# A change to a kernel

A Trainium2 kernel in Tile. Each change is traced through the code before it is run; then its result is given, and at the end why.

## The inputs

From the reference program:

~~~python
D_MODEL = 1024
BATCH = 1
SEQ = 1024
DEPTH = 1
N_MEM = 256
EPS = 1e-6
MIX_WIDTH = D_MODEL
ATTN_WIDTH = MIX_WIDTH // 2
ATTN_HEAD_DIM = 64
ATTN_Q_HEADS = ATTN_WIDTH // ATTN_HEAD_DIM
ATTN_KV_HEADS = ATTN_Q_HEADS // 4
ATTN_KV_WIDTH = ATTN_KV_HEADS * ATTN_HEAD_DIM
WINDOW = 128
BLOCK = 128
HGRN_WIDTH = MIX_WIDTH - ATTN_WIDTH
HGRN_VAL_DIM = 128
HGRN_HEADS = HGRN_WIDTH // HGRN_VAL_DIM
HGRN_KEY_DIM = 128
HGRN_FDIM = HGRN_HEADS * HGRN_KEY_DIM
CHUNK = 64
IN_SPLITS = (ATTN_WIDTH, ATTN_KV_WIDTH, ATTN_KV_WIDTH, HGRN_FDIM, HGRN_FDIM, HGRN_WIDTH, HGRN_WIDTH)
IN_PROJ_WIDTH = sum(IN_SPLITS)
CA_HEADS = 4
CA_HEAD_DIM = D_MODEL // CA_HEADS
CA_WIDTH = CA_HEADS * CA_HEAD_DIM
D_FF = 2816
CONV_WIDTH = 3
kernel_name = "hybrid_swa_sink_hgrn2_memxattn_convffn"
_first_inputs = setup_inputs
_narrow_inputs = setup_inputs
~~~

The reference program's inputs, by name, type and shape:

~~~text
x: float32 [1, 1024, 1024]
mem: float32 [1, 256, 1024]
mix_pre_norm: float32 [1, 1024]
w_in: float32 [1, 1024, 2816]
attn_sinks: float32 [1, 8]
hgrn_lb_logits: float32 [2, 512]
hgrn_out_norm: float32 [1, 128]
w_out: float32 [1, 1024, 1024]
mix_post_norm: float32 [1, 1024]
ca_pre_norm: float32 [1, 1024]
mem_norm: float32 [1, 1024]
ca_wq: float32 [1, 1024, 1024]
ca_wk: float32 [1, 1024, 1024]
ca_wv: float32 [1, 1024, 1024]
ca_wo: float32 [1, 1024, 1024]
ca_post_norm: float32 [1, 1024]
ffn_pre_norm: float32 [1, 1024]
ffn_w_up: float32 [1, 1024, 5632]
ffn_conv_w: float32 [1, 3, 5632]
ffn_conv_b: float32 [1, 5632]
ffn_w_down: float32 [1, 2816, 1024]
ffn_post_norm: float32 [1, 1024]
~~~

## The kernel

This version passes the check below.

~~~python
from contextlib import ExitStack
import numpy as np
import concourse.bass as bass
import concourse.tile as tile
from concourse import mybir
from concourse._compat import with_exitstack
F32 = mybir.dt.float32
F32R = mybir.dt.float32r
U8 = mybir.dt.uint8
AF = mybir.ActivationFunctionType
ALU = mybir.AluOpType
AX = mybir.AxisListType
PSUM = bass.MemoryType.PSUM
DRAM = bass.MemoryType.DRAM
P = 128
T = 1024
D = 1024
NM = 256
NB = T // P
KD = D // P
DFF = 2816
NF = DFF // P
EPS = 1e-6
NEG = -1e30
LEVELS = (1, 2, 4, 8, 16)
C_QA, C_KA, C_VA, C_QH, C_FH, C_IH, C_GH = 0, 512, 640, 768, 1280, 1792, 2304
@with_exitstack
def tile_layer(ctx: ExitStack, tc: tile.TileContext, a: dict, out: bass.AP):
    nc = tc.nc
    pe, act, dve, pool, sp = nc.tensor, nc.scalar, nc.vector, nc.gpsimd, nc.sync
    cpool = ctx.enter_context(tc.tile_pool(name="cpool", bufs=1))
    up = ctx.enter_context(tc.tile_pool(name="up", bufs=43))
    hs = ctx.enter_context(tc.tile_pool(name="hs", bufs=3))
    hh = ctx.enter_context(tc.tile_pool(name="hh", bufs=3))
    st = ctx.enter_context(tc.tile_pool(name="st", bufs=4))
    pj_pool = ctx.enter_context(tc.tile_pool(name="pj", bufs=2, space=PSUM))
    sm_pool = ctx.enter_context(tc.tile_pool(name="sm", bufs=4, space=PSUM))
    dram = ctx.enter_context(tc.tile_pool(name="dram", bufs=1, space=DRAM))
    count = [0]
    def nm(s):
        count[0] += 1
        return f"{s}_{count[0]}"
    def U(s, shape=(P, 1024), dt=F32):
        return up.tile(list(shape), dt, tag="u", name=nm(s))
    def HS(s, shape=(P, 1024), dt=F32):
        return hs.tile(list(shape), dt, tag="hs", name=nm(s))
    def HH(s, shape=(P, 1024), dt=F32):
        return hh.tile(list(shape), dt, tag="hh", name=nm(s))
    def ST(s, n):
        return st.tile([P, n], F32, tag=f"{s}{n}", name=nm(s))
    def PJ(s, shape=(P, 1024)):
        return pj_pool.tile(list(shape), F32, tag="pj", name=nm(s))
    def SM(s, shape=(P, 512)):
        return sm_pool.tile(list(shape), F32, tag="sm", name=nm(s))
    def split(src, hi, lo, eng=dve):
        act.copy(hi, src)
        eng.tensor_tensor(lo, src, hi.bitcast(F32), op=ALU.subtract)
    def split_u(src, s, shape=(P, 1024), eng=dve):
        hi, lo = U(s + "h", shape, F32R), U(s + "l", shape, F32R)
        split(src, hi, lo, eng)
        return hi, lo
    def rstd(ss, n=1, eps=EPS):
        r = ST("rstd", n)
        pool.tensor_scalar(r, ss, eps, None, op0=ALU.add)
        pool.tensor_tensor(r, r, mhalf[:, :n], op=ALU.pow)
        return r
    def mean_sq(src, junk):
        ss = ST("ss", 1)
        act.activation(junk, src, AF.Square, scale=1.0 / 32, accum_out=ss)
        return ss
    def bcast_row(v, s, alloc):
        t = alloc(s)
        sp.dma_start(t, v.rearrange("(a n) -> a n", a=1).to_broadcast([P, D]))
        return t
    late = tc.keep_in_program_order
    ident = cpool.tile([P, P], F32, name="ident")
    dve.memset(ident, 0.0)
    pool.affine_select(out=ident, in_=ident, compare_op=ALU.not_equal, fill=1.0,
                       base=0, pattern=[[-1, P]], channel_multiplier=1)
    mhalf = cpool.tile([P, 8], F32, name="mhalf")
    dve.memset(mhalf, -0.5)
    def load_x(tb, alloc):
        t = alloc("x")
        sp.dma_start(t, a["x"][tb * P:(tb + 1) * P, :])
        return t
    def tok_norm(xt, wrow, h):
        r = rstd(mean_sq(xt, h if h is not xt else U("sq")))
        dve.scalar_tensor_tensor(h, xt, r[:, 0:1], wrow, op0=ALU.mult, op1=ALU.mult)
        return h
    def new_half(s):
        return [(U(s + "h", (P, 2, 512), F32R), U(s + "l", (P, 2, 512), F32R)) for _ in range(4)]
    def turn_block(h, dst, b):
        for g in range(2):
            ps = SM("tp", (P, 4, P))
            for i in range(4):
                ft = g * 4 + i
                pe.transpose(ps[:, i, :], h[:, ft * P:(ft + 1) * P], ident)
            for i in range(2):
                hi, lo = dst[2 * g + i]
                c = slice(b * P, (b + 1) * P)
                split(ps[:, 2 * i:2 * i + 2, :], hi[:, :, c], lo[:, :, c])
    w_in, w_out, w_up, w_dn = a["w_in"], a["w_out"], a["ffn_w_up"], a["ffn_w_down"]
    def cols(w, *cs):
        return ("cols", [(w, c, n) for c, n in cs])
    def rows(w, *rs):
        return ("rows", [(w, r, n) for r, n in rs])
    order = [cols(w_in, (C_KA, P)), ("wide", [(w_in, C_VA, P), (w_in, C_IH, P)])]
    for j in range(4):
        order.append(cols(w_in, (C_QA + 64 * j, 64), (C_QA + 256 + 64 * j, 64)))
        if j == 1:
            order.append(("wide", [(w_in, C_IH + P, 2 * P)]))
        if j == 3:
            order.append(cols(w_in, (C_IH + 3 * P, P)))
        order += [cols(w_in, (c + P * j, P)) for c in (C_GH, C_QH, C_FH)]
    order += [cols(a["ca_wk"], (P * i, P)) for i in range(KD)]
    for k in range(KD):
        order.append(cols(a["ca_wv"], (P * k, P)))
        order.append(rows(w_out, (64 * k, 64), (256 + 64 * k, 64)) if k < 4 else rows(w_out, (P * k, P)))
    for h in range(4):
        order += [("wq", (q, h)) for q in range(2)]
    order += [rows(a["ca_wo"], (P * k, P)) for k in range(KD)]
    ups = [[cols(w_up, (P * j, P)), cols(w_up, (DFF + P * j, P))] for j in range(NF)]
    order += ups[0] + ups[1]
    groups = [(g, g + 1) for g in range(0, NF - 4, 2)] + [tuple(range(NF - 4, NF))]
    for i, g in enumerate(groups):
        for j in groups[i + 1] if i + 1 < len(groups) else ():
            order += ups[j]
        order += [rows(w_dn, (P * j, P)) for j in g]
    loaded, ready, taken = [], [], [0]
    def load_next():
        kind, arg = order[len(loaded)]
        if kind == "rows":
            t, o = (HS if arg[0][0] is a["ca_wo"] else U)("w"), 0
            for w, r, n in arg:
                sp.dma_start(t[o:o + n], w[r:r + n, :])
                o += n
        elif kind == "cols":
            t, o = U("w", (P, KD, P)), 0
            for w, c, n in arg:
                sp.dma_start(t[:, :, o:o + n], w[:, c:c + n].rearrange("(k p) n -> p k n", p=P))
                o += n
        elif kind == "wide":
            t = [U("w", (P, 4, 256)) for _ in range(2)]
            for i in range(2):
                o = 0
                for w, c, n in arg:
                    sp.dma_start(t[i][:, :, o:o + n], w[512 * i:512 * i + 512, c:c + n]
                                 .rearrange("(k p) n -> p k n", p=P))
                    o += n
        else:
            q, h = arg
            t = U("w", (P, 4, NM))
            sp.dma_start(t, a["ca_wq"][q * 512:(q + 1) * 512, h * NM:(h + 1) * NM]
                         .rearrange("(k p) n -> p k n", p=P))
        loaded.append(t)
    def ahead(la, sa):
        while len(loaded) < min(taken[0] + la, len(order)):
            load_next()
        while len(ready) < min(taken[0] + sa, len(order)):
            n = len(ready)
            t, (kind, arg) = loaded[n], order[n]
            loaded[n] = None
            if kind == "wide":
                t = [split_u(t[i], "w", (P, 4, 256)) for i in range(2)]
            elif kind != "wq":
                t = split_u(t, "w", (P, KD, P) if kind == "cols" else (P, 1024),
                            pool if arg[0][0] is a["ca_wo"] else dve)
            ready.append(t)
    def weight(la=3, sa=1):
        taken[0] += 1
        ahead(la, 0)
        ahead(0, sa)
        r = ready[taken[0] - 1]
        ready[taken[0] - 1] = None
        return r
    def feat_part(ps, wp, hts, t0, n):
        whi, wlo = wp
        half, c = t0 // 512, t0 % 512
        m = 0
        for k in range(KD):
            hhi, hlo = hts[half][k // 2]
            for l, r in ((whi, hhi), (whi, hlo), (wlo, hhi)):
                pe.matmul(ps[:, t0:t0 + n], l[:, k, :], r[:, k % 2, c:c + n],
                          start=(m == 0), stop=(m == 23))
                m += 1
    def feat(ps, wp, hts):
        whi, wlo = wp
        for k in range(KD):
            for j, (l, sel) in enumerate(((whi, 0), (whi, 1), (wlo, 0))):
                for half in range(2):
                    pe.matmul(ps[:, half * 512:(half + 1) * 512], l[:, k, :],
                              hts[half][k // 2][sel][:, k % 2, :],
                              start=(k == 0 and j == 0), stop=(k == KD - 1 and j == 2))
    def to_tokens(src, s):
        dst = U(s, (P, NB, P))
        ps = PJ("tt", (P, NB, P))
        for b in range(NB):
            pe.transpose(ps[:, b, :], src[:, b * P:(b + 1) * P], ident)
        act.copy(dst, ps)
        return dst
    def wide_block(ps, wp, hts, tb):
        half, c = tb // 4, (tb % 4) * P
        m = 0
        for k in range(KD):
            hhi, hlo = hts[half][k // 2]
            whi, wlo = wp[k // 4]
            for l, r in ((hhi, whi), (hhi, wlo), (hlo, whi)):
                pe.matmul(ps[:, tb % 4, :], l[:, k % 2, c:c + P], r[:, k % 4, :],
                          start=(m == 0), stop=(m == 23))
                m += 1
    hT = [new_half("hT"), new_half("hT")]
    xs = [load_x(0, U)]
    wrow = bcast_row(a["mix_pre_norm"], "wmix", U)
    xs += [load_x(1, U)]
    load_next()
    xs += [load_x(tb, U) for tb in range(2, 4)]
    load_next()
    xs += [load_x(tb, U) for tb in range(4, 8)]
    ps_k = PJ("pk")
    va, vh0 = U("va", (P, NB, P)), U("vh", (P, NB, P))
    for tb in range(2):
        tok_norm(xs[tb], wrow, xs[tb])
    for q in range(4):
        for tb in (2 * q, 2 * q + 1):
            turn_block(xs[tb], hT[tb // 4], tb % 4)
        if q == 0:
            first = [weight(2, 0), weight(3, 0)]
        if q < 3:
            for tb in (2 * q + 2, 2 * q + 3):
                tok_norm(xs[tb], wrow, xs[tb])
        else:
            ahead(3, 1)
        feat_part(ps_k, first[0], hT, q * 256, 256)
        if q % 2 == 0:
            ps_v = PJ("pv", (P, 4, 256))
        for tb in (2 * q, 2 * q + 1):
            wide_block(ps_v, first[1], hT, tb)
        if q % 2 == 1:
            act.copy(va[:, 2 * q - 2:2 * q + 2, :], ps_v[:, :, :P])
            act.copy(vh0[:, 2 * q - 2:2 * q + 2, :], ps_v[:, :, P:])
    pv1 = HH("pv1", (P, 2, P))
    par = cpool.tile([P, 192], F32, name="par")
    late(sp.dma_start(pv1[0:1, 0, :], a["hgrn_out_norm"].rearrange("(r n) -> r n", n=P)))
    late(sp.dma_start(pv1[1:9, 0, :], a["hgrn_lb_logits"].rearrange("l (r n) -> (l r) n", n=P)))
    late(sp.dma_start(pv1[9:53, 0, :], a["ffn_conv_b"].rearrange("(r n) -> r n", n=P)))
    late(sp.dma_start(pv1[53:97, 0, :], a["ffn_conv_w"][0].rearrange("(r n) -> r n", n=P)))
    late(sp.dma_start(pv1[0:44, 1, :], a["ffn_conv_w"][1].rearrange("(r n) -> r n", n=P)))
    late(sp.dma_start(pv1[44:88, 1, :], a["ffn_conv_w"][2].rearrange("(r n) -> r n", n=P)))
    pst = SM("pst")
    pe.transpose(pst[:, 0:97], pv1[:97, 0, :], ident[:97, :97])
    pe.transpose(pst[:, 97:185], pv1[:88, 1, :], ident[:88, :88])
    late(dve.tensor_copy(par[:, :185], pst[:, :185]))
    onw = cpool.tile([P, 1], F32, name="onw")
    dve.tensor_scalar(onw, par[:, 0:1], float(P ** 0.5), None, op0=ALU.mult)
    def conv_b(j):
        return par[:, 9 + j:10 + j]
    def conv_w(i, j):
        c = 53 + 44 * i + j
        return par[:, c:c + 1]
    lbm = cpool.tile([P, 4], F32, name="lbm")
    lb = cpool.tile([P, 4], F32, name="lb")
    omlb = cpool.tile([P, 4], F32, name="omlb")
    ksc = cpool.tile([P, 4], F32, name="ksc")
    e0 = cpool.tile([P, 8], F32, name="e0")
    dve.tensor_tensor(lbm, par[:, 1:5], par[:, 5:9], op=ALU.max)
    dve.tensor_tensor(e0[:, 0:4], par[:, 1:5], lbm, op=ALU.subtract)
    dve.tensor_tensor(e0[:, 4:8], par[:, 5:9], lbm, op=ALU.subtract)
    act.activation(e0, e0, AF.Exp)
    dve.tensor_tensor(lbm, e0[:, 0:4], e0[:, 4:8], op=ALU.add)
    dve.reciprocal(lbm, lbm)
    dve.tensor_tensor(lb, e0[:, 0:4], lbm, op=ALU.mult)
    dve.tensor_tensor(omlb, e0[:, 4:8], lbm, op=ALU.mult)
    dve.tensor_scalar(ksc, omlb, float(P ** -0.5), None, op0=ALU.mult)
    sink = cpool.tile([P, 8], F32, name="sink")
    late(sp.dma_start(sink, a["attn_sinks"].rearrange("(a n) -> a n", a=1).to_broadcast([P, 8])))
    swam = cpool.tile([P, 2 * P], F32, name="swam")
    late(sp.dma_start(swam, a["swa_mask"]))
    lvm = cpool.tile([P, 6, 32], U8, name="lvm")
    lvf = HS("lvf", (P, 6, 32))
    late(sp.dma_start(lvf, a["lev_mask"]))
    late(dve.tensor_copy(lvm, lvf))
    AT = cpool.tile([P, NB, P], F32, name="AT")
    late(pool.memset(AT, 0.0))
    Ad = cpool.tile([P, NB, 32], F32, name="Ad")
    late(pool.memset(Ad, 0.0))
    kah, kal = split_u(ps_k, "ka")
    mT = [None] * 8
    def swa(j, qh, ql):
        for g in range(2):
            s = [HS("s", (P, 2, 2, 2 * P)) for _ in range(2)]
            mx = ST("mx", 8)
            for i in range(2):
                pss = [SM("s", (P, 2, 2 * P)) for _ in range(2)]
                first = g == 0 and i == 0
                for b in range(2):
                    n = g * 4 + 2 * i + b
                    lo = P if n == 0 else 0
                    for m, (l, k) in enumerate(((qh, kah), (qh, kal), (ql, kah))):
                        for h in range(2):
                            r = slice(64 * h, 64 * h + 64)
                            pe.matmul(pss[h][:, b, lo:], l[r, n * P:(n + 1) * P],
                                      k[r, (n - 1) * P + lo:(n + 1) * P],
                                      start=(m == 0), stop=(m == 2))
                if first:
                    pool.memset(s[i][:, 0, :, :P], NEG)
                for h in range(2):
                    if first:
                        parts = ((0, 1, P), (1, 2, 0))
                    else:
                        parts = ((0, 2, 0),)
                    for b0, b1, lo in parts:
                        dve.scalar_tensor_tensor(
                            s[i][:, b0:b1, h, lo:], pss[h][:, b0:b1, lo:], 0.125,
                            swam[:, lo:].rearrange("p (a k) -> p a k", a=1)
                            .to_broadcast([P, b1 - b0, 2 * P - lo]),
                            op0=ALU.mult, op1=ALU.add)
            for i in range(2):
                dve.tensor_reduce(mx[:, 4 * i:4 * i + 4], s[i], axis=AX.X, op=ALU.max)
            sk = sink[:, j:j + 5:4].rearrange("p (a k) -> p a k", a=1).to_broadcast([P, 4, 2])
            mx3 = mx.rearrange("p (a k) -> p a k", k=2)
            dve.tensor_tensor(mx3, mx3, sk, op=ALU.max)
            nmx = ST("nmx", 8)
            dve.tensor_scalar(nmx, mx, -1.0, None, op0=ALU.mult)
            es = ST("es", 8)
            dve.tensor_tensor(es.rearrange("p (a k) -> p a k", k=2), sk,
                              mx3, op=ALU.subtract)
            act.activation(es, es, AF.Exp)
            sm = ST("sum", 8)
            for b in range(4):
                for h in range(2):
                    c = 2 * b + h
                    t = s[b // 2][:, b % 2, h]
                    act.activation(t, t, AF.Exp, bias=nmx[:, c:c + 1], accum_out=sm[:, c:c + 1])
            dve.tensor_tensor(sm, sm, es, op=ALU.add)
            ri = ST("ri", 8)
            dve.reciprocal(ri, sm)
            for b in range(4):
                t = s[b // 2][:, b % 2]
                dve.tensor_tensor(t, t, ri[:, 2 * b:2 * b + 2].rearrange("p (a k) -> p a k", k=1)
                                   .to_broadcast([P, 2, 2 * P]), op=ALU.mult)
            po = SM("po", (P, 4, P))
            for b in range(4):
                n = g * 4 + b
                kbs = (1,) if n == 0 else (0, 1)
                pt = SM("pt", (P, 2, 2, P))
                ptt = HS("ptt", (P, 2, 2, P))
                for h in range(2):
                    for kb in kbs:
                        pe.transpose(pt[:, h, kb, :], s[b // 2][:, b % 2, h, kb * P:(kb + 1) * P], ident)
                act.copy(ptt[:, :, kbs[0]:, :], pt[:, :, kbs[0]:, :])
                for h in range(2):
                    r = slice(64 * h, 64 * h + 64)
                    for kb in kbs:
                        pe.matmul(po[r, b, :], va[:, n - 1 + kb, r], ptt[:, h, kb, :],
                                  start=(kb == kbs[0]), stop=(kb == 1))
            act.copy(mT[j][:, g * 512:(g + 1) * 512], po)
    def hgrn(j, f, qP, kS, v):
        Tt = HH("Tt")
        def v3(t, h):
            return t.rearrange("p (n w h) -> p n w h", w=2, h=h)
        for li, h in enumerate((0,) + LEVELS):
            ps = SM("lv", (P, NB, 32))
            for c in range(NB):
                for b in range(4):
                    o = c * P + b * 32
                    pe.matmul(ps[b * 32:(b + 1) * 32, c, :], kS[:, o:o + 32], qP[:, o:o + 32],
                              start=True, stop=True, tile_position=(0, b * 32))
            dve.copy_predicated(Ad, lvm[:, li:li + 1, :].to_broadcast([P, NB, 32]), ps)
            if h == 0:
                dve.tensor_tensor(qP, qP, f, op=ALU.mult)
                tot, off = f, 0
                continue
            tot, off = merge(qP, kS, tot, Tt, off, h)
        for b in range(4):
            pool.tensor_copy(AT[b * 32:(b + 1) * 32, :, b * 32:(b + 1) * 32],
                             Ad[b * 32:(b + 1) * 32])
        ps = SM("lv", (P, NB, 32))
        for c in range(NB):
            for b in (0, 2):
                o = c * P + b * 32
                pe.matmul(ps[b * 32:(b + 1) * 32, c, :], kS[:, o:o + 32], qP[:, o + 32:o + 64],
                          start=True, stop=True, tile_position=(0, b * 32))
        for b in (0, 2):
            act.copy(AT[b * 32:(b + 1) * 32, :, b * 32 + 32:b * 32 + 64], ps[b * 32:(b + 1) * 32])
        tot, off = merge(qP, kS, tot, Tt, off, 32)
        ps = SM("lv", (P, NB, 64))
        for c in range(NB):
            o = c * P
            pe.matmul(ps[:64, c, :], kS[:, o:o + 64], qP[:, o + 64:o + P], start=True, stop=True)
        act.copy(AT[:64, :, 64:], ps[:64])
        tot, off = merge(qP, kS, tot, Tt, off, 64)
        S = HH("S", (P, NB, P))
        kT = HH("kT", (P, NB, P))
        for g in range(2):
            ps = SM("kt", (P, 4, P))
            for b in range(4):
                c = g * 4 + b
                if c < NB - 1:
                    pe.transpose(ps[:, b, :], kS[:, c * P:(c + 1) * P], ident)
            e = 4 if g == 0 else 3
            act.copy(kT[:, g * 4:g * 4 + e, :], ps[:, :e])
        for g in range(2):
            ps = SM("ds", (P, 4, P))
            for b in range(4):
                c = g * 4 + b
                if c == NB - 1:
                    break
                pe.matmul(ps[:, b, :], kT[:, c, :], v[:, c, :], start=True, stop=True)
                if c == 0:
                    dve.tensor_copy(S[:, 1, :], ps[:, b, :])
                else:
                    dve.scalar_tensor_tensor(S[:, c + 1, :], S[:, c, :], Tt[:, off + c:off + c + 1],
                                             ps[:, b, :], op0=ALU.mult, op1=ALU.add)
        ons = []
        for g in range(2):
            po = SM("o", (P, 4, P))
            ss = ST("oss", 4)
            for b in range(4):
                c = g * 4 + b
                pe.matmul(po[:, b, :], AT[:, c, :], v[:, c, :], start=True, stop=(c == 0))
                if c > 0:
                    pe.matmul(po[:, b, :], qP[:, c * P:(c + 1) * P], S[:, c, :], start=False, stop=True)
            on = HH("on", (P, 4, P))
            for b in range(4):
                act.activation(on[:, b, :], po[:, b, :], AF.Square, accum_out=ss[:, b:b + 1])
            r = rstd(ss, 4, EPS * P)
            dve.tensor_tensor(on, po, r.rearrange("p (a k) -> p a k", k=1).to_broadcast([P, 4, P]),
                              op=ALU.mult)
            ons.append(on)
        return ons
    def hgrn_end(j, ons):
        for g in range(2):
            pt = SM("ot", (P, 4, P))
            for b in range(4):
                pe.transpose(pt[:, b, :], ons[g][:, b, :], ident)
            m = mT[4 + j][:, g * 512:(g + 1) * 512]
            dve.scalar_tensor_tensor(m, pt.rearrange("p a k -> p (a k)"), onw[:, 0:1], m,
                                     op0=ALU.mult, op1=ALU.mult)
    def merge(qP, kS, tot, Tt, off, h):
        n = T // h
        src = tot[:, off:off + n] if tot is Tt else tot
        t2 = src.rearrange("p (n w) -> p n w", w=2)
        q4 = qP.rearrange("p (n w h) -> p n w h", w=2, h=h)
        k4 = kS.rearrange("p (n w h) -> p n w h", w=2, h=h)
        bc = [P, n // 2, h]
        dve.tensor_tensor(k4[:, :, 0, :], k4[:, :, 0, :], t2[:, :, 1:2].to_broadcast(bc), op=ALU.mult)
        dve.tensor_tensor(q4[:, :, 1, :], q4[:, :, 1, :], t2[:, :, 0:1].to_broadcast(bc), op=ALU.mult)
        noff = off + n if tot is Tt else 0
        dve.tensor_tensor(Tt[:, noff:noff + n // 2], t2[:, :, 0], t2[:, :, 1], op=ALU.mult)
        return Tt, noff
    ms = []
    def mem_load():
        for i in range(2):
            t = U("mem")
            sp.dma_start(t, a["mem"][i * P:(i + 1) * P, :])
            ms.append(t)
        wrow = bcast_row(a["mem_norm"], "wmem", U)
        for t in ms:
            tok_norm(t, wrow, t)
    def mem_norm():
        mem = []
        for q in range(2):
            hi, lo = U("memh", (P, 4, NM), F32R), U("meml", (P, 4, NM), F32R)
            for i in range(2):
                ps = PJ("tm", (P, 2, NM))
                for i2 in range(2):
                    ft = q * 4 + i * 2 + i2
                    for b in range(2):
                        pe.transpose(ps[:, i2, b * P:(b + 1) * P], ms[b][:, ft * P:(ft + 1) * P], ident)
                split(ps, hi[:, 2 * i:2 * i + 2, :], lo[:, 2 * i:2 * i + 2, :])
            mem.append((hi, lo))
        return mem
    vh = [vh0, None, None, None]
    for j in range(4):
        w = weight()
        ps = PJ("pqa")
        feat(ps, w, hT)
        mT[j] = U("mTa")
        act.copy(mT[j], ps)
        swa(j, *split_u(mT[j], "qa"))
        if j:
            hgrn_end(j - 1, ons)
        if j == 1:
            w = weight()
            vh[1:3] = [U("vh", (P, NB, P)) for _ in range(2)]
            for half in range(2):
                ps = PJ("pv", (P, 4, 256))
                for b in range(4):
                    wide_block(ps, w, hT, half * 4 + b)
                for i in range(2):
                    act.copy(vh[1 + i][:, half * 4:half * 4 + 4, :], ps[:, :, i * P:(i + 1) * P])
        if j == 3:
            w = weight()
            ps = PJ("pi")
            feat(ps, w, hT)
            vtmp = U("vtmp")
            act.copy(vtmp, ps)
            vh[3] = to_tokens(vtmp, "vh")
        v, vh[j] = vh[j], None
        w = weight()
        ps = PJ("pg")
        feat(ps, w, hT)
        mT[4 + j] = U("mTh")
        act.activation(mT[4 + j], ps, AF.Silu)
        w = weight()
        ps = PJ("pq")
        feat(ps, w, hT)
        qP = U("qP")
        act.activation(qP, ps, AF.Silu)
        w = weight()
        if j == 3:
            mem_load()
        ps = PJ("pf")
        feat(ps, w, hT)
        f = U("f")
        kS = U("kS")
        act.activation(f, ps, AF.Sigmoid)
        act.activation(kS, ps, AF.Sigmoid, scale=-1.0)
        dve.tensor_scalar(f, f, omlb[:, j:j + 1], lb[:, j:j + 1], op0=ALU.mult, op1=ALU.add)
        dve.tensor_scalar(kS, kS, ksc[:, j:j + 1], None, op0=ALU.mult)
        if j == 3:
            mem = mem_norm()
        ons = hgrn(j, f, qP, kS, v)
    def mem_proj(s):
        res = [U(s, (P, 4, NM)) for _ in range(2)]
        for dp in range(4):
            ps = PJ("pm", (P, 2, NM))
            for i in range(2):
                whi, wlo = weight(4, 2)
                if s == "cvT":
                    wo.append(weight(4, 2))
                n = 0
                for k in range(KD):
                    mh, ml = mem[k // 4]
                    for l, r in ((whi, mh), (whi, ml), (wlo, mh)):
                        pe.matmul(ps[:, i, :], l[:, k, :], r[:, k % 4, :],
                                  start=(n == 0), stop=(n == 23))
                        n += 1
            act.copy(res[dp // 2][:, (dp % 2) * 2:(dp % 2) * 2 + 2, :], ps)
        return res
    wo = []
    ckT = mem_proj("ckT")
    hgrn_end(3, ons)
    cvT = mem_proj("cvT")
    def tok_mm(ps, lhs, rhs):
        lhi, llo = lhs
        for k in range(KD):
            rhi, rlo = rhs[k]
            for j, (l, r) in enumerate(((lhi, rhi), (lhi, rlo), (llo, rhi))):
                for ch in range(2):
                    pe.matmul(ps[:, ch * 512:(ch + 1) * 512], l[:, k, :], r[:, ch * 512:(ch + 1) * 512],
                              start=(k == 0 and j == 0), stop=(k == KD - 1 and j == 2))
    def post(src, wrow, xt, alloc):
        y = alloc("y")
        r = rstd(mean_sq(src, y))
        dve.scalar_tensor_tensor(y, src, r[:, 0:1], wrow, op0=ALU.mult, op1=ALU.mult)
        dve.tensor_tensor(y, y, xt, op=ALU.add)
        return y
    w_post = bcast_row(a["mix_post_norm"], "wpost", U)
    w_pre = bcast_row(a["ca_pre_norm"], "wpre", U)
    x1d = dram.tile([NB, P, D], F32, name="x1d")
    hT2 = []
    def out_split(tb):
        mh, ml = U("mh", (P, KD, P), F32R), U("ml", (P, KD, P), F32R)
        for k in range(KD):
            split(mT[k][:, tb * P:(tb + 1) * P], mh[:, k, :], ml[:, k, :])
        return mh, ml
    def out_mm(m):
        ps = PJ("po")
        tok_mm(ps, m, wo)
        return ps
    def out_post(tb, ps):
        xt = load_x(tb, HH)
        x1 = post(ps, w_post, xt, HS)
        sp.dma_start(x1d[tb], x1)
        h = HH("h")
        tok_norm(x1, w_pre, h)
        t = U("hT2", (P, KD, P))
        for g in range(2):
            pt = SM("th", (P, 4, P))
            for b in range(4):
                ft = g * 4 + b
                pe.transpose(pt[:, b, :], h[:, ft * P:(ft + 1) * P], ident)
            act.copy(t[:, g * 4:g * 4 + 4, :], pt)
        hT2.append(t)
    WK = [[None, None] for cp in range(4)]
    def wq_turn(h):
        wst = [weight(3, 0) for _ in range(2)]
        kp = split_u(ckT[h // 2][:, (h % 2) * 2:(h % 2) * 2 + 2, :], "ck", (P, 2, NM))
        wT = []
        for d in range(2):
            hi, lo = U("wqTh", (P, D), F32R), U("wqTl", (P, D), F32R)
            for q in range(2):
                pt = SM("tq")
                for c in range(4):
                    pe.transpose(pt[:, c * P:(c + 1) * P], wst[q][:, c, d * P:(d + 1) * P], ident)
                split(pt, hi[:, q * 512:(q + 1) * 512], lo[:, q * 512:(q + 1) * 512])
            wT.append((hi, lo))
        return kp, wT
    def wk_mm(h, kp, wT):
        kh, kl = kp
        for cp in range(4):
            ps = SM("wk", (P, 2, NM))
            for i in range(2):
                ct = cp * 2 + i
                n = 0
                for d in range(2):
                    for l, r in ((wT[d][0], kh), (wT[d][0], kl), (wT[d][1], kh)):
                        pe.matmul(ps[:, i, :], l[:, ct * P:(ct + 1) * P], r[:, d, :],
                                  start=(n == 0), stop=(n == 5))
                        n += 1
            if h % 2 == 0:
                WK[cp][h // 2] = [U("WK", (P, 2, 512), F32R) for _ in range(2)]
            hi, lo = WK[cp][h // 2]
            c0 = (h % 2) * NM
            split(ps, hi[:, :, c0:c0 + NM], lo[:, :, c0:c0 + NM])
    pend, m = None, out_split(0)
    for tb in range(NB):
        ps = out_mm(m)
        if tb + 1 < NB:
            m = out_split(tb + 1)
        if pend is not None:
            out_post(*pend)
        if tb == NB - 2:
            cur = wq_turn(0)
        pend = (tb, ps)
    wk_mm(0, *cur)
    cur = wq_turn(1)
    out_post(*pend)
    for h in range(1, 4):
        wk_mm(h, *cur)
        if h < 3:
            cur = wq_turn(h + 1)
    PT = []
    def score_split(tb):
        return split_u(hT2[tb], "h2", (P, KD, P))
    def score_mm(hp2):
        hi2, lo2 = hp2
        ps = PJ("sc", (P, 4, NM))
        for k in range(KD):
            for j, (l, sel) in enumerate(((hi2, 0), (hi2, 1), (lo2, 0))):
                for hp in range(2):
                    pe.matmul(ps[:, 2 * hp:2 * hp + 2, :], l[:, k, :], WK[k // 2][hp][sel][:, k % 2, :],
                              start=(k == 0 and j == 0), stop=(k == KD - 1 and j == 2))
        return ps
    def score_post(ps):
        mx = ST("cmx", 4)
        dve.tensor_reduce(mx, ps, axis=AX.X, op=ALU.max)
        dve.tensor_scalar(mx, mx, -1.0 / 16, None, op0=ALU.mult)
        sm = ST("csum", 4)
        p = HH("p", (P, 4, NM))
        for h in range(4):
            act.activation(p[:, h, :], ps[:, h, :], AF.Exp, scale=1.0 / 16, bias=mx[:, h:h + 1],
                           accum_out=sm[:, h:h + 1])
        ri = ST("cri", 4)
        dve.reciprocal(ri, sm)
        for h in range(4):
            pool.tensor_scalar(p[:, h, :], p[:, h, :], ri[:, h:h + 1], None, op0=ALU.mult)
        pth, ptl = U("pth", (P, KD, P), F32R), U("ptl", (P, KD, P), F32R)
        p2 = p.rearrange("p h m -> p (h m)")
        for g in range(2):
            pt = SM("tp", (P, 4, P))
            for b in range(4):
                m = g * 4 + b
                pe.transpose(pt[:, b, :], p2[:, m * P:(m + 1) * P], ident)
            split(pt, pth[:, g * 4:g * 4 + 4, :], ptl[:, g * 4:g * 4 + 4, :])
        PT.append((pth, ptl))
    pend, m = None, score_split(0)
    for tb in range(NB):
        ps = score_mm(m)
        if tb + 1 < NB:
            m = score_split(tb + 1)
        if pend is not None:
            score_post(pend)
        if tb == NB - 2:
            ahead(3, 2)
        pend = ps
    VW = []
    def vw_prep(h):
        vp = split_u(cvT[h // 2][:, (h % 2) * 2:(h % 2) * 2 + 2, :], "cv", (P, 2, NM))
        return vp, [weight(3, 2) for _ in range(2)]
    cur = vw_prep(0)
    for h in range(4):
        (vh, vl), wr = cur
        if h < 3:
            cur = vw_prep(h + 1)
        for mt in range(2):
            ps = PJ("vw")
            for d in range(2):
                for j, (l, r) in enumerate(((vh, wr[d][0]), (vh, wr[d][1]), (vl, wr[d][0]))):
                    for ch in range(2):
                        pe.matmul(ps[:, ch * 512:(ch + 1) * 512], l[:, d, mt * P:(mt + 1) * P],
                                  r[:, ch * 512:(ch + 1) * 512],
                                  start=(d == 0 and j == 0), stop=(d == 1 and j == 2))
            VW.append(split_u(ps, "VW"))
        if h == 0:
            score_post(pend)
    w_post = bcast_row(a["ca_post_norm"], "wpost", U)
    w_pre = bcast_row(a["ffn_pre_norm"], "wpre", U)
    x2d = dram.tile([NB, P, D], F32, name="x2d")
    hT = []
    def att_mm(tb):
        ps = PJ("co")
        tok_mm(ps, PT[tb], VW)
        PT[tb] = None
        return ps
    def att_post(tb, ps):
        xt = HH("x1")
        sp.dma_start(xt, x1d[tb])
        x2 = post(ps, w_post, xt, HS)
        sp.dma_start(x2d[tb], x2)
        h = HH("h")
        tok_norm(x2, w_pre, h)
        if tb % 4 == 0:
            hT.append(new_half("hT3"))
        turn_block(h, hT[tb // 4], tb % 4)
    pend = None
    for tb in range(NB):
        ps = att_mm(tb)
        if pend is not None:
            att_post(*pend)
        pend = (tb, ps)
    att_post(*pend)
    yacc = [None] * NB
    def conv(ps, j):
        c = (HS if j < NF else HH)("c")
        act.activation(c, ps, AF.Identity, scale=conv_w(2, j), bias=conv_b(j))
        dve.scalar_tensor_tensor(c[:, 1:], ps[:, :T - 1], conv_w(1, j), c[:, 1:],
                                 op0=ALU.mult, op1=ALU.add)
        dve.scalar_tensor_tensor(c[:, 2:], ps[:, :T - 2], conv_w(0, j), c[:, 2:],
                                 op0=ALU.mult, op1=ALU.add)
        return c
    def up_tile(j):
        wg = weight()
        pg = PJ("ug")
        if j == 0:
            wv, pv = weight(), PJ("uv")
            for half in range(2):
                feat_part(pg, wg, hT, half * 512, 512)
                feat_part(pv, wv, hT, half * 512, 512)
        else:
            feat(pg, wg, hT)
        g = conv(pg, j)
        act.activation(g, g, AF.Gelu_apprx_tanh)
        if j:
            wv, pv = weight(sa=2), PJ("uv")
            feat(pv, wv, hT)
        v = conv(pv, NF + j)
        dve.tensor_tensor(g, g, v, op=ALU.mult)
        return split_u(g, "g")
    def down(js, gs):
        ws = [weight() for j in js]
        for tb in range(NB):
            if yacc[tb] is None:
                yacc[tb] = U("yacc")
            for ch in range(2):
                ps = SM("dn")
                n = 0
                for (ghi, glo), (whi, wlo) in zip(gs, ws):
                    for l, r in ((ghi, whi), (ghi, wlo), (glo, whi)):
                        pe.matmul(ps, l[:, tb * P:(tb + 1) * P], r[:, ch * 512:(ch + 1) * 512],
                                  start=(n == 0), stop=(n == 3 * len(js) - 1))
                        n += 1
                y = yacc[tb][:, ch * 512:(ch + 1) * 512]
                if js[0] == 0:
                    act.copy(y, ps)
                else:
                    dve.tensor_tensor(y, ps, y, op=ALU.add)
            if js[-1] == NF - 1:
                xt = HH("x2")
                sp.dma_start(xt, x2d[tb])
                y = HS("y")
                ss = ST("ss", 2)
                for ch in range(2):
                    c = slice(ch * 512, (ch + 1) * 512)
                    act.activation(y[:, c], yacc[tb][:, c], AF.Square, scale=1.0 / 32,
                                   accum_out=ss[:, ch:ch + 1])
                s1 = ST("ss", 1)
                pool.tensor_tensor(s1, ss[:, 0:1], ss[:, 1:2], op=ALU.add)
                r = rstd(s1)
                for ch in range(2):
                    c = slice(ch * 512, (ch + 1) * 512)
                    dve.scalar_tensor_tensor(y[:, c], yacc[tb][:, c], r[:, 0:1], w_fpost[:, c],
                                             op0=ALU.mult, op1=ALU.mult)
                    (dve if tb == NB - 1 else pool).tensor_tensor(y[:, c], y[:, c], xt[:, c], op=ALU.add)
                    sp.dma_start(out[tb * P:(tb + 1) * P, c], y[:, c])
    w_fpost = bcast_row(a["ffn_post_norm"], "wfp", U)
    pend = None
    for js in groups:
        gs = [up_tile(j) for j in js]
        if pend is not None:
            down(*pend)
        pend = (js, gs)
    down(*pend)
_INS = ['x', 'mem', 'mix_pre_norm', 'w_in', 'attn_sinks', 'hgrn_lb_logits', 'hgrn_out_norm',
        'w_out', 'mix_post_norm', 'ca_pre_norm', 'mem_norm', 'ca_wq', 'ca_wk', 'ca_wv', 'ca_wo',
        'ca_post_norm', 'ffn_pre_norm', 'ffn_w_up', 'ffn_conv_w', 'ffn_conv_b', 'ffn_w_down',
        'ffn_post_norm']
def _constants():
    q = np.arange(P)[:, None]
    k = np.arange(2 * P)[None, :]
    d = q + P - k
    swa = np.where((d >= 0) & (d < P), 0.0, NEG).astype(np.float32)
    s = (np.arange(P) % 32)[:, None, None]
    t = np.arange(32)[None, None, :]
    lev = [s == t] + [(s // h + 1 == t // h) & (t // h % 2 == 1) for h in LEVELS]
    lev = np.concatenate(lev, axis=1).astype(np.float32)
    return {"swa_mask": swa, "lev_mask": np.ascontiguousarray(lev)}
def kernel(**inputs):
    import concourse.bacc as _bacc
    from concourse.bass_utils import run_bass_kernel_spmd as _run
    nc = _bacc.Bacc("TRN2", target_bir_lowering=False, num_devices=1)
    arrays, args = {}, {}
    data = {}
    for name in _INS:
        v = np.asarray(inputs[name])
        data[name] = v if name == 'hgrn_lb_logits' else v[0]
    data.update(_constants())
    for name, v in data.items():
        v = np.ascontiguousarray(v)
        arrays[f"in_{name}"] = v
        args[name] = nc.dram_tensor(f"in_{name}", v.shape, mybir.dt.from_np(v.dtype),
                                    kind="ExternalInput").ap()
    out = nc.dram_tensor("out_0", (T, D), F32, kind="ExternalOutput").ap()
    with tile.TileContext(nc) as tc:
        tile_layer(tc, args, out)
    r = _run(nc, [arrays], core_ids=[0])
    return r.results[0]["out_0"].reshape(1, T, D)
~~~

## The check

Each version is built for the chip and then run in the instruction-level simulator with its race detector on. The run must end, and the outputs must be finite and agree with the reference within bounds. A version can fail by a data race, a semaphore race, a deadlock, NaN or inf, wrong values, a read of memory that it has not written, or a refusal by the build. The simulator fills memory that was never written with NaN and refuses most reads of bytes that still belong to an earlier tile. Tile gives a tile its slot at its first write; tiles of one tag take their slots in the order in which the code first writes them, while other ready work may be reordered; a deadlock over slots is found when the kernel is built. The race detector takes semaphore waits and drains, with what follows from them, as order. Queue order serves between TensorE's matmuls and transposes, except in the row-tile case below; on another engine it does not order a compute instruction's write after an earlier compute instruction's read, whatever the distance. It also counts as data races, when nothing orders them, two engines on one PSUM bank and 32-partition quadrant, reads included; two matmuls from different row tiles of one tiling mode into one bank and quadrant; and two Pool instructions in which different Q7 cores both read or both write the same 16 partitions, the cores being counted from each operand's start partition. A wait on an engine's compute instruction covers its earlier compute instructions. Most reads of SBUF or PSUM bytes last written under another tensor's name are refused, padding included.

## Change 1, to the kernel above

~~~diff
--- before.py
+++ after.py
@@ -116,8 +116,7 @@
     for k in range(KD):
         order.append(cols(a["ca_wv"], (P * k, P)))
         order.append(rows(w_out, (64 * k, 64), (256 + 64 * k, 64)) if k < 4 else rows(w_out, (P * k, P)))
-    for h in range(4):
-        order += [("wq", (q, h)) for q in range(2)]
+    order += [cols(a["ca_wq"], (P * i, P)) for i in range(KD)]
     order += [rows(a["ca_wo"], (P * k, P)) for k in range(KD)]
     ups = [[cols(w_up, (P * j, P)), cols(w_up, (DFF + P * j, P))] for j in range(NF)]
     order += ups[0] + ups[1]
@@ -126,7 +125,9 @@
         for j in groups[i + 1] if i + 1 < len(groups) else ():
             order += ups[j]
         order += [rows(w_dn, (P * j, P)) for j in g]
-    loaded, ready, taken = [], [], [0]
+    loaded, ready, taken, cap = [], [], [0], [len(order)]
+    n_cq = len(order) - 2 * NF - NF - 2 * KD
+    cap[0] = n_cq
     def load_next():
         kind, arg = order[len(loaded)]
         if kind == "rows":
@@ -147,22 +148,17 @@
                     sp.dma_start(t[i][:, :, o:o + n], w[512 * i:512 * i + 512, c:c + n]
                                  .rearrange("(k p) n -> p k n", p=P))
                     o += n
-        else:
-            q, h = arg
-            t = U("w", (P, 4, NM))
-            sp.dma_start(t, a["ca_wq"][q * 512:(q + 1) * 512, h * NM:(h + 1) * NM]
-                         .rearrange("(k p) n -> p k n", p=P))
         loaded.append(t)
     def ahead(la, sa):
-        while len(loaded) < min(taken[0] + la, len(order)):
+        while len(loaded) < min(taken[0] + la, cap[0]):
             load_next()
-        while len(ready) < min(taken[0] + sa, len(order)):
+        while len(ready) < min(taken[0] + sa, cap[0]):
             n = len(ready)
             t, (kind, arg) = loaded[n], order[n]
             loaded[n] = None
             if kind == "wide":
                 t = [split_u(t[i], "w", (P, 4, 256)) for i in range(2)]
-            elif kind != "wq":
+            else:
                 t = split_u(t, "w", (P, KD, P) if kind == "cols" else (P, 1024),
                             pool if arg[0][0] is a["ca_wo"] else dve)
             ready.append(t)
@@ -292,12 +288,12 @@
             for i in range(2):
                 pss = [SM("s", (P, 2, 2 * P)) for _ in range(2)]
                 first = g == 0 and i == 0
-                for b in range(2):
-                    n = g * 4 + 2 * i + b
-                    lo = P if n == 0 else 0
-                    for m, (l, k) in enumerate(((qh, kah), (qh, kal), (ql, kah))):
-                        for h in range(2):
-                            r = slice(64 * h, 64 * h + 64)
+                for h in range(2):
+                    r = slice(64 * h, 64 * h + 64)
+                    for b in range(2):
+                        n = g * 4 + 2 * i + b
+                        lo = P if n == 0 else 0
+                        for m, (l, k) in enumerate(((qh, kah), (qh, kal), (ql, kah))):
                             pe.matmul(pss[h][:, b, lo:], l[r, n * P:(n + 1) * P],
                                       k[r, (n - 1) * P + lo:(n + 1) * P],
                                       start=(m == 0), stop=(m == 2))
@@ -521,8 +517,9 @@
         if j == 3:
             mem = mem_norm()
         ons = hgrn(j, f, qP, kS, v)
+    cvd = dram.tile([4, P, 2, NM], F32, name="cvd")
     def mem_proj(s):
-        res = [U(s, (P, 4, NM)) for _ in range(2)]
+        res = [U(s, (P, 4, NM)) for _ in range(2)] if s == "ckT" else None
         for dp in range(4):
             ps = PJ("pm", (P, 2, NM))
             for i in range(2):
@@ -536,19 +533,24 @@
                         pe.matmul(ps[:, i, :], l[:, k, :], r[:, k % 4, :],
                                   start=(n == 0), stop=(n == 23))
                         n += 1
-            act.copy(res[dp // 2][:, (dp % 2) * 2:(dp % 2) * 2 + 2, :], ps)
+            if res is None:
+                t = HH("cv", (P, 2, NM))
+                act.copy(t, ps)
+                sp.dma_start(cvd[dp], t)
+            else:
+                act.copy(res[dp // 2][:, (dp % 2) * 2:(dp % 2) * 2 + 2, :], ps)
         return res
     wo = []
     ckT = mem_proj("ckT")
     hgrn_end(3, ons)
-    cvT = mem_proj("cvT")
+    mem_proj("cvT")
     def tok_mm(ps, lhs, rhs):
-        lhi, llo = lhs
         for k in range(KD):
+            lhi, llo = lhs[k]
             rhi, rlo = rhs[k]
             for j, (l, r) in enumerate(((lhi, rhi), (lhi, rlo), (llo, rhi))):
                 for ch in range(2):
-                    pe.matmul(ps[:, ch * 512:(ch + 1) * 512], l[:, k, :], r[:, ch * 512:(ch + 1) * 512],
+                    pe.matmul(ps[:, ch * 512:(ch + 1) * 512], l, r[:, ch * 512:(ch + 1) * 512],
                               start=(k == 0 and j == 0), stop=(k == KD - 1 and j == 2))
     def post(src, wrow, xt, alloc):
         y = alloc("y")
@@ -556,15 +558,15 @@
         dve.scalar_tensor_tensor(y, src, r[:, 0:1], wrow, op0=ALU.mult, op1=ALU.mult)
         dve.tensor_tensor(y, y, xt, op=ALU.add)
         return y
-    w_post = bcast_row(a["mix_post_norm"], "wpost", U)
-    w_pre = bcast_row(a["ca_pre_norm"], "wpre", U)
+    w_post = bcast_row(a["mix_post_norm"], "wpost", HS)
+    w_pre = bcast_row(a["ca_pre_norm"], "wpre", HH)
     x1d = dram.tile([NB, P, D], F32, name="x1d")
-    hT2 = []
+    hT = []
     def out_split(tb):
         mh, ml = U("mh", (P, KD, P), F32R), U("ml", (P, KD, P), F32R)
         for k in range(KD):
             split(mT[k][:, tb * P:(tb + 1) * P], mh[:, k, :], ml[:, k, :])
-        return mh, ml
+        return [(mh[:, k, :], ml[:, k, :]) for k in range(KD)]
     def out_mm(m):
         ps = PJ("po")
         tok_mm(ps, m, wo)
@@ -573,113 +575,85 @@
         xt = load_x(tb, HH)
         x1 = post(ps, w_post, xt, HS)
         sp.dma_start(x1d[tb], x1)
-        h = HH("h")
-        tok_norm(x1, w_pre, h)
-        t = U("hT2", (P, KD, P))
-        for g in range(2):
-            pt = SM("th", (P, 4, P))
-            for b in range(4):
-                ft = g * 4 + b
-                pe.transpose(pt[:, b, :], h[:, ft * P:(ft + 1) * P], ident)
-            act.copy(t[:, g * 4:g * 4 + 4, :], pt)
-        hT2.append(t)
-    WK = [[None, None] for cp in range(4)]
-    def wq_turn(h):
-        wst = [weight(3, 0) for _ in range(2)]
-        kp = split_u(ckT[h // 2][:, (h % 2) * 2:(h % 2) * 2 + 2, :], "ck", (P, 2, NM))
-        wT = []
-        for d in range(2):
-            hi, lo = U("wqTh", (P, D), F32R), U("wqTl", (P, D), F32R)
-            for q in range(2):
-                pt = SM("tq")
-                for c in range(4):
-                    pe.transpose(pt[:, c * P:(c + 1) * P], wst[q][:, c, d * P:(d + 1) * P], ident)
-                split(pt, hi[:, q * 512:(q + 1) * 512], lo[:, q * 512:(q + 1) * 512])
-            wT.append((hi, lo))
-        return kp, wT
-    def wk_mm(h, kp, wT):
-        kh, kl = kp
-        for cp in range(4):
-            ps = SM("wk", (P, 2, NM))
-            for i in range(2):
-                ct = cp * 2 + i
-                n = 0
-                for d in range(2):
-                    for l, r in ((wT[d][0], kh), (wT[d][0], kl), (wT[d][1], kh)):
-                        pe.matmul(ps[:, i, :], l[:, ct * P:(ct + 1) * P], r[:, d, :],
-                                  start=(n == 0), stop=(n == 5))
-                        n += 1
-            if h % 2 == 0:
-                WK[cp][h // 2] = [U("WK", (P, 2, 512), F32R) for _ in range(2)]
-            hi, lo = WK[cp][h // 2]
-            c0 = (h % 2) * NM
-            split(ps, hi[:, :, c0:c0 + NM], lo[:, :, c0:c0 + NM])
-    pend, m = None, out_split(0)
+        tok_norm(x1, w_pre, xt)
+        if tb % 4 == 0:
+            hT.append(new_half("hT2"))
+        turn_block(xt, hT[tb // 4], tb % 4)
+    pend, ms = None, [out_split(0), out_split(1)]
     for tb in range(NB):
-        ps = out_mm(m)
-        if tb + 1 < NB:
-            m = out_split(tb + 1)
+        ps = out_mm(ms.pop(0))
+        if tb + 2 < NB:
+            ms.append(out_split(tb + 2))
         if pend is not None:
             out_post(*pend)
         if tb == NB - 2:
-            cur = wq_turn(0)
+            cap[0] = len(order)
+            ahead(3, 1)
         pend = (tb, ps)
-    wk_mm(0, *cur)
-    cur = wq_turn(1)
-    out_post(*pend)
-    for h in range(1, 4):
-        wk_mm(h, *cur)
-        if h < 3:
-            cur = wq_turn(h + 1)
-    PT = []
-    def score_split(tb):
-        return split_u(hT2[tb], "h2", (P, KD, P))
-    def score_mm(hp2):
-        hi2, lo2 = hp2
-        ps = PJ("sc", (P, 4, NM))
-        for k in range(KD):
-            for j, (l, sel) in enumerate(((hi2, 0), (hi2, 1), (lo2, 0))):
-                for hp in range(2):
-                    pe.matmul(ps[:, 2 * hp:2 * hp + 2, :], l[:, k, :], WK[k // 2][hp][sel][:, k % 2, :],
-                              start=(k == 0 and j == 0), stop=(k == KD - 1 and j == 2))
-        return ps
-    def score_post(ps):
-        mx = ST("cmx", 4)
-        dve.tensor_reduce(mx, ps, axis=AX.X, op=ALU.max)
-        dve.tensor_scalar(mx, mx, -1.0 / 16, None, op0=ALU.mult)
-        sm = ST("csum", 4)
-        p = HH("p", (P, 4, NM))
-        for h in range(4):
-            act.activation(p[:, h, :], ps[:, h, :], AF.Exp, scale=1.0 / 16, bias=mx[:, h:h + 1],
-                           accum_out=sm[:, h:h + 1])
-        ri = ST("cri", 4)
-        dve.reciprocal(ri, sm)
-        for h in range(4):
-            pool.tensor_scalar(p[:, h, :], p[:, h, :], ri[:, h:h + 1], None, op0=ALU.mult)
-        pth, ptl = U("pth", (P, KD, P), F32R), U("ptl", (P, KD, P), F32R)
-        p2 = p.rearrange("p h m -> p (h m)")
-        for g in range(2):
-            pt = SM("tp", (P, 4, P))
-            for b in range(4):
-                m = g * 4 + b
-                pe.transpose(pt[:, b, :], p2[:, m * P:(m + 1) * P], ident)
-            split(pt, pth[:, g * 4:g * 4 + 4, :], ptl[:, g * 4:g * 4 + 4, :])
-        PT.append((pth, ptl))
-    pend, m = None, score_split(0)
-    for tb in range(NB):
-        ps = score_mm(m)
-        if tb + 1 < NB:
-            m = score_split(tb + 1)
-        if pend is not None:
-            score_post(pend)
-        if tb == NB - 2:
-            ahead(3, 2)
-        pend = ps
     VW = []
     def vw_prep(h):
-        vp = split_u(cvT[h // 2][:, (h % 2) * 2:(h % 2) * 2 + 2, :], "cv", (P, 2, NM))
+        t = HH("cv", (P, 2, NM))
+        sp.dma_start(t, cvd[h])
+        vp = split_u(t, "cv", (P, 2, NM))
         return vp, [weight(3, 2) for _ in range(2)]
-    cur = vw_prep(0)
+    PT = [[] for _ in range(4)]
+    qT = [None] * KD
+    def query(i):
+        w, ps = weight(), PJ("cq")
+        feat(ps, w, hT)
+        qT[i] = split_u(ps, "cq")
+    w2 = [weight(3, 2), weight(3, 1)]
+    ps2 = [PJ("cq"), PJ("cq")]
+    for half in range(2):
+        for i in range(2):
+            feat_part(ps2[i], w2[i], hT, half * 512, 512)
+        if half == 0:
+            out_post(*pend)
+    for i in range(2):
+        qT[i] = split_u(ps2[i], "cq")
+    def scores(h):
+        kh, kl = split_u(ckT[h // 2][:, (h % 2) * 2:(h % 2) * 2 + 2, :], "ck", (P, 2, NM))
+        p = [HH("p", (P, 4, NM)) for _ in range(2)]
+        for t2 in range(4):
+            ps = SM("sc", (P, 2, NM))
+            for i in range(2):
+                c = slice((2 * t2 + i) * P, (2 * t2 + i + 1) * P)
+                m = 0
+                for d in range(2):
+                    qh, ql = qT[2 * h + d]
+                    for l, r in ((qh, kh), (qh, kl), (ql, kh)):
+                        pe.matmul(ps[:, i, :], l[:, c], r[:, d, :], start=(m == 0), stop=(m == 5))
+                        m += 1
+            mx = ST("cmx", 2)
+            dve.tensor_reduce(mx, ps, axis=AX.X, op=ALU.max)
+            dve.tensor_scalar(mx, mx, -1.0 / 16, None, op0=ALU.mult)
+            sm = ST("csum", 2)
+            pt = p[t2 // 2][:, (t2 % 2) * 2:(t2 % 2) * 2 + 2, :]
+            for i in range(2):
+                act.activation(pt[:, i, :], ps[:, i, :], AF.Exp, scale=1.0 / 16, bias=mx[:, i:i + 1],
+                               accum_out=sm[:, i:i + 1])
+            ri = ST("cri", 2)
+            dve.reciprocal(ri, sm)
+            dve.tensor_tensor(pt, pt, ri.rearrange("p (a k) -> p a k", k=1).to_broadcast([P, 2, NM]),
+                              op=ALU.mult)
+        qT[2 * h] = qT[2 * h + 1] = None
+        return p
+    def probs(h, p):
+        for half in range(2):
+            hi, lo = U("pth", (P, 2, 512), F32R), U("ptl", (P, 2, 512), F32R)
+            for mt in range(2):
+                ps = SM("tp")
+                for b in range(4):
+                    pe.transpose(ps[:, b * P:(b + 1) * P], p[half][:, b, mt * P:(mt + 1) * P], ident)
+                split(ps, hi[:, mt, :], lo[:, mt, :])
+            PT[h].append((hi, lo))
+    for h in range(3):
+        query(2 * h + 2)
+        p = scores(h)
+        query(2 * h + 3)
+        if h == 2:
+            cur = vw_prep(0)
+        probs(h, p)
     for h in range(4):
         (vh, vl), wr = cur
         if h < 3:
@@ -694,22 +668,25 @@
                                   start=(d == 0 and j == 0), stop=(d == 1 and j == 2))
             VW.append(split_u(ps, "VW"))
         if h == 0:
-            score_post(pend)
-    w_post = bcast_row(a["ca_post_norm"], "wpost", U)
-    w_pre = bcast_row(a["ffn_pre_norm"], "wpre", U)
+            p = scores(3)
+        if h == 2:
+            probs(3, p)
+    w_post = bcast_row(a["ca_post_norm"], "wpost", HS)
+    w_pre = bcast_row(a["ffn_pre_norm"], "wpre", HH)
     x2d = dram.tile([NB, P, D], F32, name="x2d")
     hT = []
     def att_mm(tb):
         ps = PJ("co")
-        tok_mm(ps, PT[tb], VW)
-        PT[tb] = None
+        c = slice((tb % 4) * P, (tb % 4 + 1) * P)
+        tok_mm(ps, [(PT[h][tb // 4][0][:, mt, c], PT[h][tb // 4][1][:, mt, c])
+                    for h in range(4) for mt in range(2)], VW)
         return ps
     def att_post(tb, ps):
         xt = HH("x1")
         sp.dma_start(xt, x1d[tb])
         x2 = post(ps, w_post, xt, HS)
         sp.dma_start(x2d[tb], x2)
-        h = HH("h")
+        h = xt
         tok_norm(x2, w_pre, h)
         if tb % 4 == 0:
             hT.append(new_half("hT3"))
~~~

### Trace

1. Hunks in order.
- `order`: eight `cols(a["ca_wq"], ...)` replace the `("wq", ...)` entries; tag "u".
- `cap`, `n_cq`: limit on `ahead`.
- `load_next`/`ahead`: the wq branch goes.
- `swa`: `h` becomes the outer matmul loop; banks `pss[0]`, `pss[1]`.
- `cvd`: DRAM tile; `mem_proj("cvT")` stages through HH.
- `tok_mm`: takes a list of (hi, lo) pairs.
- `w_post`, `w_pre`: now HS and HH.
- `out_split` runs two ahead; `out_post` fills `hT` through `turn_block`.
- WK and the old score code go; `query`, `scores`, `probs` come.
- VW loop: places `scores(3)` and `probs(3, p)`. `att_mm` indexes `PT[h][tb // 4]`; `att_post` reuses `xt`.

2. Does `n_cq` point at the first ca_wq entry? After it come 8 ca_wq, 8 ca_wo, 2·22 ups and 22 w_dn, together 82; the code subtracts 44 + 22 + 16 = 82. The last `weight(4, 2)` in `mem_proj` has `taken[0] = n_cq`, and `ready` reaches min(n_cq + 2, n_cq) = n_cq. At tb = 6 `cap[0] = len(order)` and `ahead(3, 1)` loads three entries and splits one. Eight weights are taken by `w2` and `query(2..7)`, then eight by `vw_prep`. Counts match.

3. `swa`: could two row tiles meet in one bank? `r` is rows 0–63 for h = 0 and 64–127 for h = 1, writing `pss[0]` and `pss[1]`, two live tiles and so two banks. The groups for b = 0 and b = 1 in one bank run one after another; the Trainium skill's PSUM page says a first matmul clears only the bits of the bank, so b = 0's finished data stays. A reused "sm" slot waits for the readers of the older tile, which themselves waited for its matmuls. Closed.

4. `cvd`: chunk dp holds features 2dp and 2dp+1, exactly head h = dp; `act.copy(t, ps)` fills `t`, the DMA writes all of `cvd[dp]`, and `sp.dma_start(t, cvd[h])` reads the same name. Tile tracks the DRAM tile, so the read waits for the write's completion.

5. Indices of attention. `qT[2h+d]` holds features of chunk 2h+d by 1024 tokens; `ckT[h // 2][:, (h % 2) * 2 + d]` is the same feature chunk. `scores` for t2 = 0, 1, 3 writes blocks 0–1, 2–3, 6–7 into `p[t2 // 2]`, positions 0–1, 2–3, 2–3. `probs` puts block 4·half + b at columns b·128 of `hi[:, mt]`. `att_mm` for tb = 0, 5, 7 reads half 0 columns 0–127, half 1 columns 128–255, half 1 columns 384–511. Its pairs run (h, mt), and `VW` is appended in that order. The scale 1/16 fits width 256; the max is scaled and negated before use as bias. Values agree.

6. Names rebound: `ms` changes after `mem_load` and `mem_norm` have run. `hT` becomes the new list before any `out_post`, and again only after `query(7)`. `cur` is set at h == 2. `qT[6]`, `qT[7]` exist before `scores(3)`.

7. PJ has two slots. `ps2[0]` takes block 6's slot and `ps2[1]` block 7's, yet `out_post(*pend)` for block 7 is written after the first use of `ps2[1]`. Is that a cycle? The readers of block 7's `ps` are ACT's square and DVE's multiply; beside `ps` they need `w_post`, an HS slot and `st` slots. Nothing in them needs `ps2[1]`, so the slot comes free and the PE write follows. The second half waits for `turn_block` of block 7, which is written before it. No cycle.

8. "u", 43 slots, in the projection: mT 8, wo 16, ckT 2, splits up to 6, first hT half 8: 40. `new_half` for tb = 4 comes at loop trip 5, after `out_split(7)`, so mT is out: 16 + 2 + 6 + 16 = 40. At trip 6: wo 16, ckT 2, hT 16, one split pair 2, at most 5 for weights: 41.

9. Query phase: at `vw_prep(0)` even a lingering hT gives 16 + 2 + 4 + 8 + 2 + 8 = 40. VW loop, h = 2: PT 12, VW 8, cv 4, wr 8, ups 5, new VW 4: 41. h = 3: PT 16, VW 12, cv 2, wr 4, ups 5, new VW 4: 43, an exact fit.

10. Then `att_post(0)`: PT 16, VW 16, ups 5, `new_half` 8: 45. Two tiles, hi and lo of `dst[3]`, have no slot. Before, each `PT[tb]` pair freed early; now four half-0 pairs last until `att_mm(3)`. Does `att_mm(3)` depend on `dst[3]`? It needs PT, VW and block 1's PJ slot, which frees after `post` of block 1. That needs HH x1 (w_pre, x1 of block 0, x1 of block 1: three) and HS y (w_post, two y). Block 0's x1 is released by transposes into SM tiles; stuck splits hold only the g = 1 tile of blocks 0 and 1, of four SM slots. No other "u" first write lies between. Other ready work may pass the blocked split, so `att_mm(3)` runs, the half-0 PT pairs free 8 slots, and `dst[3]` is written. The overrun closes as a delay.

11. HH elsewhere: p two tiles plus one cv is three; cv ends with `split_u`. At h = 2 in the VW loop `vw_prep(3)` takes the third slot while p of `scores(3)` waits for `probs`; cv of the prior head has ended. HS: `w_post` ends with `out_post(7)`; at most three ca_wo loads stand there, each freed by its split on `pool`, SBUF only.

12. Operands: `scores` PSUM tiles are 2 KiB, one bank; ACT and DVE read them, GpSimd no longer touches p. `split` reads one PSUM tensor on DVE. The `(P, 2, ·)` tiles are written whole before reading. The added `st` tags replace as many padded ones.

13. Weighing: indices, names and banks close. The riskiest new access is the first write of `dst[3]` in `att_post(0)`; it waits on `att_mm(3)`, which needs nothing from it. A pass is forecast, with a slot deadlock as the remaining risk.

Verdict before the run: it passes the check (chance of passing: 80 in 100).

### Result

The version passed the check.

## Why change 1 passed

A near version deadlocked:

~~~text
DeadlockException: Deadlock detected!
Tile ml_593_4984 (needed by I-4986, InstTensorTensor from kernel.py::57) is waiting for a slot of tag 'u' of pool 'up' (bufs=43); all of that tag's slots are held by ckT_474_4146, ckT_475_4147, cvT_509_4416, cvT_510_4417, hT2h_581_4908, hT2h_583_4910, hT2h_585_4912, hT2h_587_4914, hT2l_582_4909, hT2l_584_4911, hT2l_586_4913, hT2l_588_4915, mTa_183_1524, mTa_278_2514, mTa_366_3298, mTa_94_746, mTh_141_1017, mTh_239_2013, mTh_327_2797, mTh_422_3648, mh_592_4983, w_557_4679, w_560_4685, wh_505_4375, wh_516_4428, wh_522_4465, wh_529_4503, wh_535_4539, wh_542_4577, wh_548_4613, wh_555_4651, wh_558_ [cut]
[cut]
~~~

From that version to this one (the hunks that bear on the fault; 3 others are left out):

~~~diff
--- before.py
+++ after.py
@@ -126,5 +126,7 @@
             order += ups[j]
         order += [rows(w_dn, (P * j, P)) for j in g]
-    loaded, ready, taken = [], [], [0]
+    loaded, ready, taken, cap = [], [], [0], [len(order)]
+    n_cq = len(order) - 2 * NF - NF - 2 * KD
+    cap[0] = n_cq
     def load_next():
         kind, arg = order[len(loaded)]
@@ -149,7 +151,7 @@
         loaded.append(t)
     def ahead(la, sa):
-        while len(loaded) < min(taken[0] + la, len(order)):
+        while len(loaded) < min(taken[0] + la, cap[0]):
             load_next()
-        while len(ready) < min(taken[0] + sa, len(order)):
+        while len(ready) < min(taken[0] + sa, cap[0]):
             n = len(ready)
             t, (kind, arg) = loaded[n], order[n]
@@ -516,6 +518,7 @@
             mem = mem_norm()
         ons = hgrn(j, f, qP, kS, v)
+    cvd = dram.tile([4, P, 2, NM], F32, name="cvd")
     def mem_proj(s):
-        res = [U(s, (P, 4, NM)) for _ in range(2)]
+        res = [U(s, (P, 4, NM)) for _ in range(2)] if s == "ckT" else None
         for dp in range(4):
             ps = PJ("pm", (P, 2, NM))
@@ -531,10 +534,15 @@
                                   start=(n == 0), stop=(n == 23))
                         n += 1
-            act.copy(res[dp // 2][:, (dp % 2) * 2:(dp % 2) * 2 + 2, :], ps)
+            if res is None:
+                t = HH("cv", (P, 2, NM))
+                act.copy(t, ps)
+                sp.dma_start(cvd[dp], t)
+            else:
+                act.copy(res[dp // 2][:, (dp % 2) * 2:(dp % 2) * 2 + 2, :], ps)
         return res
     wo = []
     ckT = mem_proj("ckT")
     hgrn_end(3, ons)
-    cvT = mem_proj("cvT")
+    mem_proj("cvT")
     def tok_mm(ps, lhs, rhs):
         for k in range(KD):
@@ -579,10 +587,15 @@
         if pend is not None:
             out_post(*pend)
+        if tb == NB - 2:
+            cap[0] = len(order)
+            ahead(3, 1)
         pend = (tb, ps)
     VW = []
     def vw_prep(h):
-        vp = split_u(cvT[h // 2][:, (h % 2) * 2:(h % 2) * 2 + 2, :], "cv", (P, 2, NM))
+        t = HH("cv", (P, 2, NM))
+        sp.dma_start(t, cvd[h])
+        vp = split_u(t, "cv", (P, 2, NM))
         return vp, [weight(3, 2) for _ in range(2)]
-    PT = [None] * KD
+    PT = [[] for _ in range(4)]
     qT = [None] * KD
     def query(i):
~~~

The easiest place to break is tag "u" with 43 slots while `out_split` runs two ahead and `new_half("hT2")` takes 8 tiles. The near version stops at `ml_593_4984`. By counting `nm` calls it is likely the lo tile of `out_split(4)`.

Its visible holders, the `wh` names aside, are ckT 2, cvT 2, hT2 8, mT 8, `mh_592` and raw `w_557`, `w_560`: 23. The `wh` names from 505 to 555 are eight, so `wo` is likely 16 tiles. `wh_558` and a later pair, likely ca_wq, add 4. That is 43; the list is cut, so the unseen names are inferred. mT cannot leave before later `out_split` calls, which need those slots.

Two edits answer this. `cap[0] = n_cq` with `min(taken[0] + la, cap[0])` keeps the six ca_wq tiles out until `cap[0] = len(order)` at `tb == NB - 2`, after `out_split(7)`. `sp.dma_start(cvd[dp], t)` takes cvT's two out of "u". The same point then holds 35, and the lo tile is the 36th. The deciding rule is first-write slot allocation, as the check states it; the counts come from the code and message.

Later, the half-wise `PT` frees the first-half pairs after `att_mm(3)`, which lets `dst[3]` be written. What the older `PT` does there was not run.

The trace in hindsight. The forecast was right. Steps 8 to 10 decided it, by counting tag "u" under the `cap` arithmetic of step 2: 82 entries follow `n_cq`, and the recounts 40, 40, 41, then 40, 41, 43 and 45 hold.

Step 8 did not name `cap` as the guard, though its 40 contains no ca_wq tiles. Step 10's doubt, whether `dst[3]` waits on itself, is settled by the build: `att_mm(3)` needs nothing from it, and it frees 8 slots. The peak inside `mem_proj` was left uncounted. The pass settles that for the build and leaves the chip open.

To carry over. When a kernel prefetches weights into a tag shared with long-lived activations, count the tag at the first write of each new tile, prefetched raw and split weights included, and ask whether the holders need a later first write of that tag to be released.
